# A change to a kernel

A Trainium2 kernel in raw Bass. Each change is traced through the code before it is run; then its result is given, and at the end why.

## The inputs

From the reference program:

~~~python
D_MODEL = 2048
BATCH = 1
SEQ = 512
DEPTH = 1
CHUNK = 64
WINDOW = 128
WINDOW_CHUNKS = WINDOW // CHUNK
ROPE_THETA = 10000.0
EPS = 1e-6
Q_BLOCK = 128
MASK_VALUE = -1e30
A_HEADS = 16
A_KV_HEADS = 2
A_HEAD_DIM = 64
A_WIDTH = A_HEADS * A_HEAD_DIM
B_HEADS = 8
B_Q_LORA = 512
B_KV_LORA = 256
B_NOPE = 128
B_ROPE = 64
B_V = 128
B_WIDTH = B_HEADS * B_V
MIX_WIDTH = A_WIDTH + B_WIDTH
A_Q_COLS = A_WIDTH
A_K_COLS = A_KV_HEADS * A_HEAD_DIM
A_V_COLS = A_KV_HEADS * A_HEAD_DIM
A_G_COLS = A_WIDTH
B_CQ_COLS = B_Q_LORA
B_CKV_COLS = B_KV_LORA
B_KR_COLS = B_ROPE
B_G_COLS = B_WIDTH
IN_COLS = A_Q_COLS + A_K_COLS + A_V_COLS + A_G_COLS + B_CQ_COLS + B_CKV_COLS + B_KR_COLS + B_G_COLS
kernel_name = "hybrid_swa_sink_mla_gated_block"
_drawn_inputs = setup_inputs
def setup_inputs(seed: int = 0) -> dict:
    key = jax.random.key(seed)
    ks = jax.random.split(key, 10)
    f32 = jnp.float32
    x = jax.random.normal(ks[0], (BATCH, SEQ, D_MODEL), f32)
    norm_in_w = 1.0 + 0.02 * jax.random.normal(ks[1], (D_MODEL,), f32)
    w_in = jax.random.normal(ks[2], (D_MODEL, IN_COLS), f32) * D_MODEL ** -0.5
    sinks_a = jax.random.normal(ks[3], (A_HEADS,), f32)
    q_a_norm_w = 1.0 + 0.02 * jax.random.normal(ks[4], (B_Q_LORA,), f32)
    w_q_b = jax.random.normal(ks[5], (B_Q_LORA, B_HEADS * (B_NOPE + B_ROPE)), f32) * B_Q_LORA ** -0.5
    kv_a_norm_w = 1.0 + 0.02 * jax.random.normal(ks[6], (B_KV_LORA,), f32)
    w_kv_b = jax.random.normal(ks[7], (B_KV_LORA, B_HEADS * (B_NOPE + B_V)), f32) * B_KV_LORA ** -0.5
    w_out = jax.random.normal(ks[8], (MIX_WIDTH, D_MODEL), f32) * MIX_WIDTH ** -0.5
    final_norm_w = 1.0 + 0.02 * jax.random.normal(ks[9], (D_MODEL,), f32)
    return {"x": x, "norm_in_w": norm_in_w, "w_in": w_in, "sinks_a": sinks_a,
            "q_a_norm_w": q_a_norm_w, "w_q_b": w_q_b, "kv_a_norm_w": kv_a_norm_w,
            "w_kv_b": w_kv_b, "w_out": w_out, "final_norm_w": final_norm_w}
def setup_inputs(seed=0):
    import zlib
    import numpy as np
    out = dict(_drawn_inputs(seed))
    spreads = {}
    factors = {'norm_in_w': 8.0,
     'sinks_a': 8.0,
     'q_a_norm_w': 8.0,
     'kv_a_norm_w': 8.0,
     'final_norm_w': 2.786}
    for name, (base, spread) in spreads.items():
        noise = np.random.default_rng([zlib.crc32(name.encode()), seed]).standard_normal(out[name].shape)
        drawn = base * np.exp(spread * noise) if base else spread * noise
        out[name] = __import__('jax').numpy.asarray(drawn.astype(out[name].dtype))
    for name, factor in factors.items():
        out[name] = (out[name] * factor).astype(out[name].dtype)
    return out
~~~

## The kernel

This version passes the check below. Parts that the changes do not touch are left out, as marked.

~~~python
from contextlib import ExitStack
import concourse.bass as bass
import numpy as np
from concourse import mybir
ALU = mybir.AluOpType
ACT = mybir.ActivationFunctionType
AX = mybir.AxisListType
F32 = mybir.dt.float32
F32R = mybir.dt.float32r
BF16 = mybir.dt.bfloat16
P = 128
D_MODEL, SEQ = 2048, 512
CHUNK = 64
EPS = 1e-6
MASK_VALUE = -1e30
A_HEADS, A_KV_HEADS, A_DIM = 16, 2, 64
B_HEADS, B_NOPE, B_ROPE, B_V = 8, 128, 64, 128
Q_LORA, KV_LORA = 512, 256
A_SCALE = A_DIM ** -0.5
B_SCALE = (B_NOPE + B_ROPE) ** -0.5
K_IN = D_MODEL // P
TOK = SEQ // P
A_TILES = A_HEADS * A_DIM // P
B_TILES = B_HEADS * B_V // P
MIX_TILES = A_TILES + B_TILES
CQ_T, CKV_T = Q_LORA // P, KV_LORA // P
CE = 1024
# ... lines 28 to 30 left out
KR_AT = 6
QA_LAST = 13
SPLIT_A_AT = QA0 + 14
# ... lines 34 to 37 left out
CHUNKS = WO0 + 32
RAW, HL = 2, 4
XS = 4
WARM = 14
AHEAD = 3
T_CQ, T_KR, T_QA, T_GT = 4, 8, 9, 17
T_PB = T_GT + 16
PAIRS = B_HEADS // 2
PB_TILES = 7
A_QUADS, A_CHUNKS = 4, SEQ // CHUNK
AT_SCORES = [{2: 0, 5: 1, 8: 2, 11: 3}] * 4
AT_TRANSPOSE = [{5: 0, 8: 1, 11: 2, 14: 3}] * 4
AT_PV = [{7: 0, 10: 1, 13: 2, 16: 3}] * 4
Q_SPLIT_AT, GATED_AT = 13, 1
LATENT_AT, LATENT_LOW_AT = {9: 0, 10: 1, 12: 2, 13: 3}, {10: (0,), 11: (1,), 13: (2, 3)}
B_STEPS = ("S0 F S1 L F T0 S2 F T1 S3 F T2 S4 F T3 S5 F S6 F V0 T4 S7 F T5 F T6 F T7 F").split()
B_PIECES = [((4, (0, 1)),), ((4, (2, 3)),), ((5, (0, 1)),), ((5, (2, 3)),), ((0, (0, 1)),), ((6, (0, 1)),), ((6, (2, 3)),),
            ((3, (0, 1)),), ((1, (0, 1)),), ((2, (0, 1)),), ()]
CHUNK_OF_TILE = (0, 2, 2, 0, 0, 1, 1)
TILE_ORDER = (4, 5, 0, 6, 3, 1, 2)
TILE_POS = {j: n for n, j in enumerate(TILE_ORDER)}
SPLIT = {j: n for n, j in enumerate(j for j in TILE_ORDER if j != 4)}
B_SPLITS, B_OWN_SPLITS = {4: 5, 5: 0, 6: 6, 8: 3}, [{0: (1,), 1: (2,)}, {0: (1,), 1: (2,)}, {0: (1,), 1: (2,)}, {0: (1, 2)}]
B_CHUNKS = [{2: (5,), 4: (6,), 10: (7,)}, {1: (8,), 3: (9,), 10: (10,)}, {1: (11,), 3: (12,), 10: (13,)},
            {1: (14,), 4: (15,), 6: (16,), 8: (17,), 10: (18,)}]
B_ROTARY = [{3: (0,), 4: (1, 2), 5: (3,), 6: (4,), 7: (5,)}] + [{2: (0,), 3: (1,), 4: (2, 3), 5: (4,), 6: (5,)}] * 3
B_ROTARY_FIRST, B_ROTARY_SECOND, B_ROTARY_HIGH = 8, 1, (0, 1, 1, 0)
B_TAKE = (9, 7, 7, 7)
T_BANK = (6, 6, 7, 6, 6, 6, 5, 6)
M_AT = {3: 2, 5: 3, 7: 4, 9: 5, 10: 6}
OUT_PIECES = [2, 1, 1, 1, 1, 1, 2, 2, 2, 1, 2]
def build(nc, w_stream, x_t, x_nat, gains, final_w, tables, out):
    with ExitStack() as ctx:
        def sem(name):
            return ctx.enter_context(nc.semaphore(name))
        def bank(name):
            return ctx.enter_context(nc.psum_tensor(name, [P, 512], F32))
        base = (nc.sbuf_base + 31) // 32 * 32
        place = [base]
        def at(name, shape, dt, offset):
            return nc.alloc_sbuf_tensor_at(name, shape, dt, offset=offset)
        def region(nbytes):
            start = place[0]
            place[0] += (nbytes + 31) // 32 * 32
            return start
# ... lines 83 to 85 left out
        KB = 1024
# ... lines 87 to 105 left out
        mask_b = at("mask_b", [P, SEQ], BF16, r_consts)
# ... lines 107 to 110 left out
        st_b = at("st_b", [P, 4, 4], F32, region(64))
# ... lines 112 to 114 left out
        r_rot = region(4096)
        cos_r = at("cos_r", [P, SEQ], F32, r_rot)
        sin_r = at("sin_r", [P, SEQ], F32, r_rot + 2048)
        gate_tmp = at("gate_tmp", [P, 2, SEQ], F32, r_rot)
        cos_b = [at("cos_b0", [P, SEQ], F32, r_x + 48 * KB), at("cos_b", [P, SEQ], F32, r_rot)]
        sin_b = [at("sin_b0", [P, SEQ], F32, r_x + 50 * KB), at("sin_b", [P, SEQ], F32, r_rot + 2048)]
        r_ckv = region(8192)
        ckv_hi = at("ckv_hi", [P, CKV_T, SEQ], F32R, r_ckv)
        ckv_lo = at("ckv_lo", [P, CKV_T, SEQ], F32R, r_ckv + 4096)
        fw = at("fw", [P, D_MODEL], F32, r_ckv)
        r_cq = region(8192)
        cq = at("cq", [P, CQ_T, SEQ], F32, r_cq)
        kr_hi = at("kr_hi", [P, SEQ], F32R, region(2048))
        kr_lo = at("kr_lo", [P, SEQ], F32R, region(2048))
        r_tmp = region(6144)
        t1 = at("t1", [P, SEQ], F32, r_tmp)
        t2 = at("t2", [P, SEQ], F32, r_tmp + 2048)
        t3 = at("t3", [P, SEQ], F32, r_tmp + 4096)
        t1_r, t2_r, t3_r = (at(f"t{n + 1}_r", [P, SEQ], F32R, r_tmp + 2048 * n) for n in range(3))
        r4 = region(36 * KB)
        xs = at("xs", [P, 2, CE], F32, r4)
        sq = at("sq", [P, 2, CE], F32, r4 + 8 * KB)
        sq_hi = at("sq_hi", [P, SEQ], F32R, r4 + 10 * KB)
        sq_lo = at("sq_lo", [P, SEQ], F32R, r4 + 12 * KB)
        acc = at("acc", [P, CE], F32, r4 + 16 * KB)
        ckv = at("ckv", [P, CKV_T, SEQ], F32, r4 + 20 * KB)
        v_t = at("v_t", [P, CHUNK + SEQ], F32, r4 + 24 * KB)
        qs = at("qs", [P, 2, A_CHUNKS, 2, CHUNK], F32R, r4)
        k_parts = at("k_parts", [P, 2, CHUNK + SEQ], F32R, r4 + 8 * KB)
        va = at("va", [P, A_CHUNKS, 2, A_DIM], F32R, r4 + 12 * KB + 512)
        pa = at("pa", [P, 2, 4, P], F32, r4 + 16 * KB + 512)
        o_low = at("o_low", [P, 2, 2, CHUNK], F32, r4 + 20 * KB + 512)
        pta_hi = at("pta_hi", [P, SEQ], F32R, r4 + 21 * KB + 512)
        pta_lo = at("pta_lo", [P, SEQ], F32R, r4 + 23 * KB + 512)
        k_dup = at("k_dup", [P, A_KV_HEADS, SEQ], F32, r4 + 26 * KB + 512)
        v_f = at("v_f", [P, A_CHUNKS, P], F32, r4 + 30 * KB + 512)
        qn_hi, qn_lo, kn_hi, kn_lo, qr, vb_hi, vb_lo = ([] for _ in range(7))
        for par, r in enumerate((r_x, r4)):
            for n, (kept, name) in enumerate(((qn_hi, "qn_hi"), (qn_lo, "qn_lo"), (kn_hi, "kn_hi"), (kn_lo, "kn_lo"), (qr, "qr"))):
                kept.append(at(f"{name}{par}", [P, 2, SEQ], F32R, r + 4 * KB * n))
            vb_hi.append(at(f"vb_hi{par}", [P, TOK, 2 * P], F32R, r + 20 * KB))
            vb_lo.append(at(f"vb_lo{par}", [P, TOK, 2 * P], F32R, r + 24 * KB))
        pb = at("pb", [P, 4, SEQ], F32, r4 + 28 * KB)
        m_at = [r_cq, r_x, r_x + 8 * KB, r_x + 16 * KB, r_x + 32 * KB, r_x + 40 * KB, r_x + 24 * KB, r_x + 48 * KB]
        mx_hi = [at(f"mx_hi{j}", [P, 2, SEQ], F32R, o) for j, o in enumerate(m_at)]
        mx_lo = [at(f"mx_lo{j}", [P, 2, SEQ], F32R, o + 4 * KB) for j, o in enumerate(m_at)]
        y = at("y", [P, TOK, D_MODEL], F32, r4)
        junk = at("junk", [P, SEQ], F32, r4 + 32 * KB)
        y_gained = at("y_gained", [P, SEQ], F32, r4 + 34 * KB)
        fin_t = at("fin_t", [P, 4], F32, region(16))
        HALF, BY_ACT = SEQ // 2, 896
        assert place[0] <= nc.sbuf_usable_end, place[0]
        xs_at = [xs[:, 0, :], xs[:, 1, :]] + [mixed[:, 2 * i:2 * i + 2, :].rearrange("p a b -> p (a b)") for i in range(2)]
        sq_at = [acc[:, :], sq[:, 0, :], sq[:, 1, :]] + [mixed[:, 2 * i:2 * i + 2, :].rearrange("p a b -> p (a b)") for i in range(2, 7)]
        B = [bank(f"bank{i}") for i in range(8)]
        def turned(w):
            u, n = w % 8, P * (w % 4 + 1)
            return B[T_BANK[u]][:, 0:n]
        w_landed = [sem(f"w_landed{i}") for i in range(RAW)]
        w_hi_ready, w_lo_ready, w_used = sem("w_hi_ready"), sem("w_lo_ready"), sem("w_used")
        x_landed = [sem(f"x_landed{i}") for i in range(XS)]
        x_first, x_hi_ready, x_lo_ready, x_squared, x_summed = sem("x_first"), sem("x_hi_ready"), sem("x_lo_ready"), sem("x_squared"), sem("x_summed")
        gains_landed, tables_landed, rot_landed = sem("gains_landed"), sem("tables_landed"), sem("rot_landed")
        fold_landed, kr_folded = sem("fold_landed"), sem("kr_folded")
        y0_landed, y_landed = sem("y0_landed"), sem("y_landed")
        consts_set = sem("consts_set")
        norm_hi, norm_sum, norm_total, norm_root, norm_recip = sem("norm_hi"), sem("norm_sum"), sem("norm_total"), sem("norm_root"), sem("norm_recip")
        proj_done, proj_evac, gate_evac = sem("proj_done"), sem("proj_evac"), sem("gate_evac")
        rotated, lat_scaled, lat_hi, lat_lo = sem("rotated"), sem("lat_scaled"), sem("lat_hi"), sem("lat_lo")
        v_turned, v_kept, squares = sem("v_turned"), sem("v_kept"), sem("squares")
        a_zeroed, a_q_hi, a_q_lo, a_kv_hi, a_kv_lo = sem("a_zeroed"), sem("a_q_hi"), sem("a_q_lo"), sem("a_kv_hi"), sem("a_kv_lo")
        a_scores, a_summed, a_max, a_shift, a_exp, a_recip, a_probs = sem("a_scores"), sem("a_summed"), sem("a_max"), sem("a_shift"), sem("a_exp"), sem("a_recip"), sem("a_probs")
        a_low = sem("a_low")
        a_turned, a_pt_hi, a_pt_lo, a_pv, a_out = sem("a_turned"), sem("a_pt_hi"), sem("a_pt_lo"), sem("a_pv"), sem("a_out")
        gate_silu, gated = sem("gate_silu"), sem("gated")
        cqs_split, b_hi, b_lo = sem("cqs_split"), sem("b_hi"), sem("b_lo")
        b_rot_evac, b_rot, b_rot_hi, b_rot_lo = sem("b_rot_evac"), sem("b_rot"), sem("b_rot_hi"), sem("b_rot_lo")
        b_mask, b_scores, b_max, b_exp, b_recip, b_probs = sem("b_mask"), sem("b_scores"), sem("b_max"), sem("b_exp"), sem("b_recip"), sem("b_probs")
        b_turned, b_pt_hi, b_pt_lo, b_pv, b_out = sem("b_turned"), sem("b_pt_hi"), sem("b_pt_lo"), sem("b_pv"), sem("b_out")
        m_hi, m_lo, m_lo_pool = sem("m_hi"), sem("m_lo"), sem("m_lo_pool")
        o_done, o_evac, o_squared, o_gained, o_sum, o_total, o_root = sem("o_done"), sem("o_evac"), sem("o_squared"), sem("o_gained"), sem("o_sum"), sem("o_total"), sem("o_root")
        o_recip, o_scaled, o_scaled_act, stored = sem("o_recip"), sem("o_scaled"), sem("o_scaled_act"), sem("stored")
        block = ctx.enter_context(nc.Block())
        @block.sync
        def _(sp):
            for j in range(8):
                if j >= RAW:
                    sp.wait_ge(w_lo_ready, j - 1)
                sp.dma_start(w_raw[:, j % RAW, :], w_stream[j, :, :]).then_inc(w_landed[j % RAW], 16)
                if j >= XS:
# ... lines 205 to 223 left out
        def _(pool):
            def low_part(c, s):
                pool.wait_ge(w_hi_ready, c + 1)
                pool.tensor_tensor(w_lo[:, s % HL, :], w_raw[:, s % RAW, :], w_hi[:, s % HL, :].bitcast(F32), ALU.subtract)\
                    .then_inc(w_lo_ready, 1)
            def b_tile_low(p, j):
                n, par = 6 * p + SPLIT[j], p % 2
                pool.wait_ge(b_hi, n + 1)
                src = b_tmp[:, n % 2, :]
                if j in (1, 2):
                    dst, hi = vb_lo[par][:, 2 * j - 2:2 * j, :], vb_hi[par][:, 2 * j - 2:2 * j, :]
                    src = src.rearrange("p (a b) -> p a b", a=2)
                else:
                    dst, hi = (kn_lo, kn_hi) if j in (0, 3) else (qn_lo, qn_hi)
                    dst, hi = dst[par][:, j in (3, 6), :], hi[par][:, j in (3, 6), :]
                pool.tensor_tensor(dst, src, hi.bitcast(F32), ALU.subtract).then_inc(b_lo, 1)
            def mixed_low(j):
                pool.wait_ge(m_hi, j + 1)
                if j == 6:
                    pool.wait_ge(b_lo, 6 * PAIRS)
                pool.tensor_tensor(mx_lo[j][:, :, :], mixed[:, 2 * j:2 * j + 2, :], mx_hi[j][:, :, :].bitcast(F32), ALU.subtract)\
                    .then_inc(m_lo_pool, 1)
# ... lines 246 to 292 left out
        def _(act):
            def high_part(c, s):
                act.wait_ge(w_landed[s % RAW], 8 * (c - s % RAW) + 16)
                if not isinstance(c, int) or c >= HL:
                    act.wait_ge(w_used, c - (HL - 1))
                act.activation(w_hi[:, s % HL, :], w_raw[:, s % RAW, :], ACT.Copy).then_inc(w_hi_ready, 1)
            def x_high(j):
                act.wait_ge(x_landed[j % XS], 16 * (j // XS + 1))
                for h in range(2):
                    k = 2 * j + h
                    ins = act.activation(x_hi[:, k, :], xs_at[j % XS][:, SEQ * h:SEQ * h + SEQ], ACT.Copy, scale=g_in[:, k:k + 1])
                    if k == 0:
                        ins.then_inc(x_first, 1)
                ins.then_inc(x_hi_ready, 1)
            def x_square(j):
                act.activation(sq_at[j], xs_at[j % XS], ACT.Square).then_inc(x_squared, 1)
            act.dma_start(gain[:, :], gains[:, :]).then_inc(gains_landed, 16)
            act.dma_start(ident[:, :], tables[:, 0:P]).then_inc(tables_landed, 16)
            def preload(func):
                act.activation(preloaded[:, :], eps[:, :], func)
# ... lines 313 to 324 left out
            def root(n, total, width):
                act.wait_ge(norm_total, n)
                act.wait_ge(consts_set, 1)
                act.activation(t2[:, :], total, ACT.Sqrt, bias=eps[:, :], scale=1.0 / width).then_inc(norm_root, 1)
            def a_split_k(t):
                act.wait_ge(a_scores, 4 * t)
                act.activation(k_parts[:, 0, CHUNK:], k_dup[:, t // 2, :], ACT.Copy).then_inc(a_kv_hi, 1)
            def a_split_v(t):
                act.wait_ge(a_pv, 4 * t + 1)
                g = t // 2
                act.activation(va[:, :, 0, :], v_f[:, :, 64 * g:64 * g + 64], ACT.Copy).then_inc(a_kv_hi, 1)
            def a_split_q(t):
                act.wait_ge(a_scores, 4 * t)
                for e in range(2):
                    h = slice(64 * e, 64 * e + 64)
                    act.activation(qs[h, :, :, e, :], mixed[h, 2 * t:2 * t + 2, :].rearrange("p m (c q) -> p m c q", q=CHUNK), ACT.Copy)\
                        .then_inc(a_q_hi, 1)
            for c in range(GT0):
# ... lines 343 to 362 left out
                if c == QA0 + 4:
# ... lines 364 to 366 left out
                    act.wait_ge(lat_scaled, 1)
                    act.activation(ckv_hi[:, :, :], ckv[:, :, :], ACT.Copy).then_inc(lat_hi, 1)
            def a_exps(t, u):
                slot = u % 2
                act.wait_ge(a_shift, A_QUADS * t + u + 1)
                st = st_a[:, slot, :, :]
                for k in range(4):
                    act.activation(B[4][:, P * k:P * k + P], pa[:, slot, k, :], ACT.Exp,
                                   bias=st[:, 1, k:k + 1], scale=A_SCALE, accum_out=st[:, 3, k:k + 1])
                act.activation(st[:, 4, :], st[:, 2, :], ACT.Exp).then_inc(a_exp, 1)
            def a_pt_high(t, u):
                act.wait_ge(a_turned, A_QUADS * t + u + 3)
                act.wait_ge(a_pv, A_QUADS * t + u + 1)
                act.activation(pta_hi[:, :], B[6][:, :], ACT.Copy).then_inc(a_pt_hi, 1)
            def a_low_halves(t, i):
                act.wait_ge(a_pv, A_QUADS * t + i + 2)
                by_head = B[7][:, :].rearrange("p (c m e q) -> p e m c q", c=2, m=2, e=2)
                act.activation(o_low[0:64, :, :, :], by_head[64:128, 0], ACT.Copy)
                act.activation(o_low[64:128, :, :, :], by_head[0:64, 1], ACT.Copy).then_inc(a_low, 1)
            for t in range(4):
                for hf in range(17):
# ... lines 388 to 401 left out
                    if hf in LATENT_AT and t == 3:
                        act.wait_ge(w_used, GT0 + 28)
                        k = LATENT_AT[hf]
                        act.activation(cqs_hi[:, k, :], cq[:, k, :], ACT.Copy).then_inc(cqs_split, 1)
                    if hf == 12 and t == 3:
                        act.wait_ge(w_used, GT0 + 30)
# ... lines 408 to 411 left out
                for ct in range(4):
                    act.wait_ge(gate_evac, 4 * t + (TOK + ct + 1))
                    dst = gate_tmp[:, ct, :] if ct < 2 else mixed[:, 2 * t + A_TILES + ct - 2, :]
                    act.activation(dst, dst, ACT.Silu).then_inc(gate_silu, 1)
            def b_rotary_high(p, h):
                own = slice(64 * h, 64 * h + 64)
                act.wait_ge(b_rot, p + 1)
                act.activation(qr[p % 2][own, h, :], t3[own, :], ACT.Copy, scale=B_SCALE).then_inc(b_rot_hi, 1)
            def b_tile_high(p, j):
                idx, n = PB_TILES * p + TILE_POS[j], 6 * p + SPLIT[j]
                par, bk = p % 2, B[idx % 4]
                scale = B_SCALE if j >= 5 else 1.0
                act.wait_ge(proj_done, T_PB + idx + 1)
                if p > 0:
                    act.wait_ge(b_lo, n - 1)
                    act.activation(b_tmp[:, n % 2, :], bk[:, :], ACT.Copy, scale=scale)
                if j in (1, 2):
                    dst, src = vb_hi[par][:, 2 * j - 2:2 * j, :], bk[:, :].rearrange("p (a b) -> p a b", a=2)
                else:
                    dst, src = {0: kn_hi, 3: kn_hi, 5: qn_hi, 6: qn_hi}[j][par][:, {0: 0, 3: 1, 5: 0, 6: 1}[j], :], bk[:, :]
                act.activation(dst, src, ACT.Copy, scale=scale).then_inc(b_hi, 1)
            def b_expo(w):
                u = w % 8
                n = P * (u % 4 + 1)
                act.wait_ge(b_max, w + 1)
                act.activation(B[4 + u % 2][:, 0:n], B[4 + u % 2][:, 0:n], ACT.Exp, bias=st_b[:, u % 4, 0:1], scale=-1.0,
                               accum_out=st_b[:, u % 4, 2:3]).then_inc(b_exp, 1)
            def b_pt_high(w):
                i = w % 4
                act.wait_ge(b_turned, w + 5)
                if i == 0:
                    act.wait_ge(b_pv, w // 4 + 1)
                act.activation(ptb_hi[:, 0:i + 1, P * i:P * i + P], turned(w).rearrange("p (a b) -> p a b", a=i + 1),
                               ACT.Copy).then_inc(b_pt_hi, 1)
            def mixed_high(j):
                if j == 0:
                    act.wait_ge(lat_lo, 2 + CQ_T)
                elif j < 3:
                    act.wait_ge(b_scores, 24)
                elif j == 3 or j == 6:
                    act.wait_ge(b_pv, 7)
# ... lines 453 to 456 left out
                if j >= 4:
                    act.wait_ge(b_out, 2 * (j - 4) + 3)
                act.activation(mx_hi[j][:, :, :], mixed[:, 2 * j:2 * j + 2, :], ACT.Copy).then_inc(m_hi, 1)
            act.wait_ge(w_used, PB0)
            b_tile_high(0, 5)
# ... lines 462 to 506 left out
            def out_squares(n):
                for t in range(TOK):
                    act.wait_ge(o_evac, 4 * n + (t + 5))
                    act.wait_ge(o_squared, 4 * n + (t + 1))
                    act.activation(junk[:, :], y[:, t, bass.ds(SEQ * n, SEQ)], ACT.Square, accum_out=sumsq[:, t, bass.ds(n, 1)]).then_inc(o_squared, 1)
# ... lines 512 to 523 left out
            for t in range(TOK - 1):
# ... lines 525 to 530 left out
                act.wait_ge(o_gained, 8 + t + 1)
                act.activation(y[:, t, 0:CE], y[:, t, 0:CE], ACT.Copy, scale=fin[:, t, 2:3]).then_inc(o_scaled_act, 1)
            act.wait_ge(o_evac, 12 + 3 + 5)
            act.wait_ge(o_squared, 12 + 3 + 1)
# ... lines 535 to 542 left out
            act.wait_ge(o_gained, 12)
            act.activation(y[:, 3, 0:BY_ACT], y[:, 3, 0:BY_ACT], ACT.Copy, scale=fin[:, 3, 2:3]).then_inc(o_scaled_act, 1)
            act.wait_ge(o_scaled_act, 4)
            act.dma_start(out[0, P * 3:, 0:BY_ACT], y[:, 3, 0:BY_ACT]).then_inc(stored, 16)
        @block.vector
        def _(dve):
# ... lines 549 to 558 left out
            def w_low(c):
                dve.wait_ge(w_hi_ready, c + 1)
                dve.tensor_tensor(w_lo[:, c % HL, :], w_raw[:, c % RAW, :], w_hi[:, c % HL, :].bitcast(F32), ALU.subtract).then_inc(w_lo_ready, 1)
            def x_sum(i):
                dve.wait_ge(x_squared, i + 1)
                if i >= 2:
                    dve.wait_ge(x_summed, i - 1)
                dve.tensor_tensor(acc[:, :], acc[:, :], sq_at[i], ALU.add).then_inc(x_summed, 1)
            for j in range(8):
                w_low(j)
# ... lines 569 to 583 left out
            def halves(total, hi, lo, n):
                dve.wait_ge(norm_hi, 2 * n - 1)
                dve.tensor_copy(hi[:, :], total).then_inc(norm_hi, 1)
                dve.wait_ge(norm_hi, 2 * n)
                return dve.tensor_tensor(lo[:, :], total, hi[:, :].bitcast(F32), ALU.subtract)
            dve.tensor_tensor(t1[:, :], acc[:, 0:SEQ], acc[:, SEQ:CE], ALU.add).then_inc(norm_hi, 1)
            halves(t1[:, :], t2_r, t3_r, 1).then_inc(norm_sum, 1)
            dve.wait_ge(norm_root, 1)
# ... lines 592 to 596 left out
            def rotate_terms(src, cos, sin, count, evac=proj_evac):
                dve.tensor_tensor(t1[:, :], src[:, :], cos[:, :], ALU.mult)
                for q in range(4):
                    o = q ^ 1
                    ins = dve.tensor_tensor(t2[32 * q:32 * q + 32, :], src[32 * o:32 * o + 32, :], sin[32 * q:32 * q + 32, :], ALU.mult)
                ins.then_inc(evac, 1)
                dve.wait_ge(evac, count)
# ... lines 604 to 649 left out
            dve.wait_ge(lat_scaled, 2)
            dve.tensor_tensor(t3[:, :], t1[:, :], t2[:, :], ALU.add).then_inc(norm_hi, 1)
            dve.wait_ge(fold_landed, 16)
            dve.wait_ge(norm_total, 3)
            dve.tensor_copy(fold_r[:, :], fold[:, :])
            halves(t3[:, :], t1_r, t2_r, 4).then_inc(rotated, 1)
            dve.wait_ge(kr_folded, 1)
            dve.tensor_copy(kr_hi[:, :], B[5][:, :]).then_inc(lat_hi, 1)
            dve.wait_ge(lat_hi, 2)
            dve.tensor_tensor(kr_lo[:, :], B[5][:, :], kr_hi[:, :].bitcast(F32), ALU.subtract).then_inc(lat_lo, 1)
            dve.wait_ge(norm_total, 3)
            dve.wait_ge(lat_lo, 1)
            dve.memset(k_parts[:, :, 0:CHUNK].bitcast(F32), 0.0).then_inc(a_zeroed, 1)
            dve.sem_inc(gate_evac, 4)
            def turn_queries(m):
                dve.wait_ge(proj_done, T_QA + 1 + m)
                dve.wait_ge(rotated, 2 + m)
                rotate_terms(B[m], cos_r, sin_r, T_QA + 1 + m)
                dve.tensor_tensor(mixed[:, m, :], t1[:, :], t2[:, :], ALU.add).then_inc(rotated, 1)
            def a_maxima(t, u):
                slot, n = u % 2, A_QUADS * t + u
# ... lines 671 to 685 left out
                dve.scalar_tensor_tensor(out=st[:, 1, :], in0=st[:, 0, :], scalar=-A_SCALE, op0=ALU.mult,
                                         in1=neg_sinks[:, of_quad], op1=ALU.min).then_inc(a_max, 1)
                dve.wait_ge(a_max, 2 * n + 2)
                dve.tensor_tensor(st[:, 2, :], st[:, 1, :], sinks[:, of_quad], ALU.add).then_inc(a_shift, 1)
            def a_normalise(t, u):
                slot, n = u % 2, A_QUADS * t + u
                st = st_a[:, slot, :, :]
                dve.wait_ge(a_exp, n + 1)
                dve.tensor_tensor(st[:, 5, :], st[:, 3, :], st[:, 4, :], ALU.add).then_inc(a_recip, 1)
                dve.wait_ge(a_recip, 2 * n + 1)
                dve.reciprocal(st[:, 5, :], st[:, 5, :]).then_inc(a_recip, 1)
                dve.wait_ge(a_recip, 2 * n + 2)
                dve.tensor_tensor(pa[:, slot, :, :], B[4][:, :].rearrange("p (a b) -> p a b", a=4), st[:, 5, :].unsqueeze(2).to_broadcast([P, 4, P]), ALU.mult)\
                    .then_inc(a_probs, 1)
            def a_pt_low(t, u):
                dve.wait_ge(a_pt_hi, A_QUADS * t + u + 1)
                dve.tensor_tensor(pta_lo[:, :], B[6][:, :], pta_hi[:, :].bitcast(F32), ALU.subtract).then_inc(a_pt_lo, 1)
            def a_take(t, i):
                dve.wait_ge(a_low, A_QUADS * t + i + 1)
                by_head = B[7][:, :].rearrange("p (c m e q) -> p e m c q", c=2, m=2, e=2)
                for e in range(2):
                    h = slice(64 * e, 64 * e + 64)
                    out_e = mixed[h, bass.ds(2 * t, 2), P * i:P * i + P].rearrange("p m (c q) -> p m c q", c=2)
                    ins = dve.tensor_tensor(out_e, by_head[h, e], o_low[h, :, :, :], ALU.add)
                ins.then_inc(a_out, 1)
            def a_split_k(t):
                dve.wait_ge(a_kv_hi, t + 1)
                dve.tensor_tensor(k_parts[:, 1, CHUNK:], k_dup[:, t // 2, :], k_parts[:, 0, CHUNK:].bitcast(F32), ALU.subtract).then_inc(a_kv_lo, 1)
            def a_split_v(t):
                dve.wait_ge(a_kv_hi, t + 2)
                g = t // 2
                dve.tensor_tensor(va[:, :, 1, :], v_f[:, :, 64 * g:64 * g + 64], va[:, :, 0, :].bitcast(F32), ALU.subtract)\
                    .then_inc(a_kv_lo, 1)
            def a_split_q(t):
                for e in range(2):
                    h, o = slice(64 * e, 64 * e + 64), slice(64 - 64 * e, 128 - 64 * e)
                    dve.wait_ge(a_q_hi, 2 * t + e + 1)
                    ins = dve.tensor_tensor(qs[o, :, :, e, :], mixed[h, 2 * t:2 * t + 2, :].rearrange("p m (c q) -> p m c q", q=CHUNK),
                                            qs[h, :, :, e, :].bitcast(F32), ALU.subtract)
                ins.then_inc(a_q_lo, 1)
            def gate(t):
                for ct in range(2):
                    dve.wait_ge(gate_silu, 4 * t + ct + 1)
                    dve.wait_ge(a_out, 4 * t + 5)
                    dve.tensor_tensor(mixed[:, 2 * t + ct, :], mixed[:, 2 * t + ct, :], gate_tmp[:, ct, :], ALU.mult).then_inc(gated, 1)
# ... lines 731 to 736 left out
            for t in range(4):
# ... lines 738 to 761 left out
                for ct in range(4):
# ... lines 763 to 765 left out
                    dst = gate_tmp[:, ct, :] if ct < 2 else mixed[:, 2 * t + A_TILES + ct - 2, :]
                    dve.tensor_tensor(dst, B[ct][:, :], rstd[:, :], ALU.mult).then_inc(gate_evac, 1)
                    if ct == 1:
                        a_take(t, AT_PV[t][16])
            def b_rotary(p, part):
                bk, own = B[(PB_TILES * p + TILE_POS[4]) % 4], min(p, 1)
                if part == 0:
                    dve.wait_ge(proj_done, T_PB + PB_TILES * p + TILE_POS[4] + 1)
                    dve.wait_ge(rot_landed, 32 * own + 32)
                    if p > 0:
                        dve.wait_ge(b_rot_lo, 2 * p)
                if part < 4:
                    o = part ^ 1
                    dve.tensor_tensor(t2[32 * part:32 * part + 32, :], bk[32 * o:32 * o + 32, :], sin_b[own][32 * part:32 * part + 32, :], ALU.mult)
                elif part == 4:
                    dve.tensor_tensor(t1[:, :], bk[:, :], cos_b[own][:, :], ALU.mult).then_inc(b_rot_evac, 1)
                else:
                    dve.wait_ge(b_rot_evac, p + 1)
                    dve.tensor_tensor(t3[:, :], t1[:, :], t2[:, :], ALU.add).then_inc(b_rot, 1)
            def b_tile_low(j):
                par, bk = 0, B[TILE_POS[j] % 4]
# ... lines 787 to 794 left out
                else:
                    dst, hi, src = kn_lo[par][:, j // 3, :], kn_hi[par][:, j // 3, :], bk[:, :]
                dve.tensor_tensor(dst, src, hi.bitcast(F32), ALU.subtract).then_inc(b_lo, 1)
            def b_rotary_low(p, h):
                own, other = slice(64 * h, 64 * h + 64), slice(64 - 64 * h, 128 - 64 * h)
                dve.wait_ge(b_rot_hi, 2 * p + h + 1)
                dve.scalar_tensor_tensor(out=qr[p % 2][other, h, :], in0=t3[own, :], scalar=B_SCALE, op0=ALU.mult,
                                         in1=qr[p % 2][own, h, :].bitcast(F32), op1=ALU.subtract).then_inc(b_rot_lo, 1)
            def b_maxima(w):
                u = w % 8
                n = P * (u % 4 + 1)
                dve.wait_ge(b_scores, w + 1)
                sc = B[4 + u % 2][:, 0:n]
                dve.tensor_tensor_reduce(sc, sc, mask_b[:, SEQ - n:], -1.0, 3e38, ALU.add, ALU.min, st_b[:, u % 4, 0:1]).then_inc(b_max, 1)
            def b_normalise(w):
                u = w % 8
                n = P * (u % 4 + 1)
                dve.wait_ge(b_exp, w + 1)
                dve.reciprocal(st_b[:, u % 4, 3:4], st_b[:, u % 4, 2:3]).then_inc(b_recip, 1)
                dve.wait_ge(b_recip, w + 1)
                dve.wait_ge(b_turned, w + 1)
                dve.tensor_scalar(pb[:, u % 4, 0:n], B[4 + u % 2][:, 0:n], st_b[:, u % 4, 3:4], None, ALU.mult).then_inc(b_probs, 1)
            def b_pt_low(w):
                i = w % 4
                dve.wait_ge(b_pt_hi, w + 1)
                dve.tensor_tensor(ptb_lo[:, 0:i + 1, P * i:P * i + P], turned(w).rearrange("p (a b) -> p a b", a=i + 1),
                                  ptb_hi[:, 0:i + 1, P * i:P * i + P].bitcast(F32), ALU.subtract).then_inc(b_pt_lo, 1)
            def b_take(head):
                dve.wait_ge(b_pv, head + 2)
                m = mixed[:, A_TILES + head, :]
                dve.tensor_tensor(m, B[7][:, :], m, ALU.mult).then_inc(b_out, 1)
            dve.memset(mask_b[:, :], 0.0).then_inc(b_mask, 1)
            dve.wait_ge(b_mask, 1)
            dve.memset(mask_b[0:CHUNK, SEQ - CHUNK:], MASK_VALUE).then_inc(b_mask, 1)
            for part in range(6):
                b_rotary(0, part)
            dve.wait_ge(b_mask, 2)
            b_tile_low(5)
            b_rotary_low(0, 0)
            b_tile_low(0)
            b_rotary_low(0, 1)
            for j in (6, 3):
                b_tile_low(j)
            dve.wait_ge(gate_silu, 16)
            for p in range(PAIRS):
                f, late = 0, None
                for step in B_STEPS:
# ... lines 842 to 883 left out
            def residual(n, t):
                dve.wait_ge(o_done, 4 * n + (t + 1))
                ys = y[:, t, bass.ds(SEQ * n, SEQ)]
                dve.tensor_tensor(ys, B[t][:, :], ys, ALU.add).then_inc(o_evac, 1)
            for t in range(TOK):
                residual(0, t)
# ... lines 890 to 906 left out
            dve.wait_ge(o_total, 1)
            dve.tensor_scalar(fin_t[:, 2:3], fin[:, 3, 0:1], 1.0 / D_MODEL, EPS, ALU.mult, ALU.add).then_inc(o_sum, 1)
            dve.wait_ge(o_done, 16)
            for h in range(2):
                ys = y[:, 3, 3 * SEQ + HALF * h:3 * SEQ + HALF * h + HALF]
                dve.tensor_tensor(ys, B[3][:, HALF * h:HALF * h + HALF], ys, ALU.add).then_inc(o_evac, 1)
            dve.wait_ge(o_evac, 12 + 3 + 6)
            dve.scalar_tensor_tensor(out=junk[:, HALF:], in0=ys, scalar=1.0, op0=ALU.mult, in1=ys, op1=ALU.mult, accum_out=fin_t[:, 1:2])\
# ... lines 915 to 926 left out
        def _(pe):
            def three(dst, ah, al, bh, bl, start, stop, frees_chunk=False):
                ins = pe.matmul(dst, ah, bh, start=start, stop=False)
                if frees_chunk:
                    ins.then_inc(w_used, int(frees_chunk))
                pe.matmul(dst, al, bh, start=False, stop=False)
                return pe.matmul(dst, ah, bl, start=False, stop=stop)
            def columns(s, banks, tiles, ks, frees_chunk, width=SEQ):
                for ct in tiles:
                    for n, k in enumerate(ks):
                        o = width * n + P * ct
                        ins = three(B[banks[ct]][:, :], w_hi[:, s % HL, o:o + P], w_lo[:, s % HL, o:o + P],
                                    x_hi[:, k, :], x_lo[:, k, :], k == 0, k == K_IN - 1, frees_chunk and ct == tiles[0] and n == 0)
                    if ks[-1] == K_IN - 1:
                        ins.then_inc(proj_done, 1)
            def rotary_key(half):
                for n in range(8):
                    k, both = 8 * half + n, w_hi[:, (KR0 + half) % HL, P * n:P * n + P]
                    ins = pe.matmul(B[4][:, :], both, x_hi[:, k, :], start=k == 0, stop=False)
                    if n == 0:
                        ins.then_inc(w_used, 1)
                    ins = pe.matmul(B[4][:, :], both, x_lo[:, k, :], start=False, stop=k == K_IN - 1)
                if half == 1:
                    ins.then_inc(proj_done, 1)
# ... lines 951 to 982 left out
            pe.wait_ge(consts_set, 2)
            def added(bk, table, hi, lo):
                pe.matmul(bk[:, :], table[:, :], hi[:, :], start=True, stop=False)
                return pe.matmul(bk[:, :], table[:, :], lo[:, :], start=False, stop=True)
            pe.wait_ge(norm_sum, 1)
            added(B[7], ones_r, t2_r, t3_r).then_inc(norm_total, 1)
            for s in range(8):
                pe.wait_ge(w_lo_ready, CQ0 + s + 1)
# ... lines 991 to 994 left out
            for s in range(QA_LAST):
# ... lines 996 to 1003 left out
                for ct in range(4):
                    if s == 7 and ct == 2:
                        pe.wait_ge(rotated, 2)
                        pe.wait_ge(norm_root, 3)
                        added(B[5], fold_r, t1_r, t2_r).then_inc(kr_folded, 1)
                    if s == 8 and ct == 1:
                        pe.wait_ge(lat_lo, 2)
# ... lines 1011 to 1017 left out
                if s == 3:
# ... lines 1019 to 1023 left out
                    pe.wait_ge(norm_sum, 2)
                    added(B[4], ones_r, t1_r, t2_r).then_inc(norm_total, 1)
                    pe.wait_ge(norm_sum, 3)
                    added(B[5], ones_r, sq_hi, sq_lo).then_inc(norm_total, 1)
            for ct in range(4):
                for s in range(QA_LAST, 16):
# ... lines 1030 to 1034 left out
            def a_score(t, u):
                if t > 0 or u > 0:
                    pe.wait_ge(a_probs, A_QUADS * t + u)
                else:
                    pe.wait_ge(proj_evac, T_QA + 6)
                for c in range(2):
                    keys = slice(CHUNK * (2 * u + c), CHUNK * (2 * u + c) + P)
                    by_part = B[4 + c][:, :].rearrange("p (l m b) -> p l m b", l=2, m=2)
                    for m in range(2):
                        q = qs[:, m, 2 * u + c, :, :].rearrange("p e q -> p (e q)")
                        ins = pe.matmul(by_part[:, :, m, :], q, k_parts[:, :, keys], start=m == 0, stop=m == 1)
                ins.then_inc(a_scores, 1)
            def a_transpose(t, u):
                slot = u % 2
                pe.wait_ge(a_probs, A_QUADS * t + u + 1)
                pe.wait_ge(a_pt_lo, A_QUADS * t + u + 1)
                if t == 0 and u == 0:
                    pe.wait_ge(proj_evac, T_QA + 7)
                for k in range(4):
                    ins = pe.transpose(B[6][:, P * k:P * k + P], pa[:, slot, k, :], ident[:, :])
                ins.then_inc(a_turned, 1)
            def a_product(t, i):
                pe.wait_ge(a_pt_lo, A_QUADS * t + i + 2)
                pe.wait_ge(a_out, A_QUADS * t + i + 1)
                if t == 0 and i == 0:
                    pe.wait_ge(proj_evac, T_QA + 8)
                if i == 0:
                    pe.wait_ge(a_kv_lo, t // 2 * 2 + 2)
                for c in range(2):
                    v, of_chunk = va[:, 2 * i + c, :, :].rearrange("p a b -> p (a b)"), slice(2 * P * c, 2 * P * c + 2 * P)
                    pe.matmul(B[7][:, of_chunk], v, pta_hi[:, of_chunk], start=c == 0, stop=False)
                    ins = pe.matmul(B[7][:, of_chunk], v, pta_lo[:, of_chunk], start=False, stop=c == 1)
                ins.then_inc(a_pv, 1)
# ... lines 1068 to 1086 left out
            def bank_free(idx):
                if idx < 4:
                    pe.wait_ge(gate_evac, 4 * 4 + idx + 1)
                    return
                p, pos = divmod(idx - 4, PB_TILES)
                j = TILE_ORDER[pos]
                if j == 4:
                    pe.wait_ge(b_rot_evac, p + 1)
                elif p == 0:
                    pe.wait_ge(b_lo, SPLIT[j] + 1)
                else:
                    pe.wait_ge(b_hi, 6 * p + SPLIT[j] + 1)
# ... lines 1099 to 1126 left out
            def b_score(w):
                h, i, par = w % 8 // 4, w % 4, w // 8 % 2
                n = P * (i + 1)
                if w >= 2:
                    pe.wait_ge(b_probs, w - 1)
                if w % 8 == 1 and w > 1:
                    pe.wait_ge(b_pt_lo, w - 1)
                if i == 0:
                    pe.wait_ge(b_rot_lo, 2 * (w // 8) + h + 1)
                    pe.wait_ge(b_lo, 6 * (w // 8) + (2, 4)[h])
                dst = B[4 + w % 2][:, 0:n]
                q = slice(P * i, P * i + P)
                pe.matmul(dst, qr[par][:, h, q], kr_hi[:, 0:n], start=True, stop=False)
                pe.matmul(dst, qr[par][:, h, q], kr_lo[:, 0:n], start=False, stop=False)
                three(dst, qn_hi[par][:, h, q], qn_lo[par][:, h, q], kn_hi[par][:, h, 0:n], kn_lo[par][:, h, 0:n], False, True).then_inc(b_scores, 1)
            def b_transpose(w):
                pe.wait_ge(b_probs, w + 1)
                if T_BANK[w % 8] == 5:
                    pe.wait_ge(b_probs, w + 2)
                elif T_BANK[w % 8] == 7:
                    pe.wait_ge(b_out, w // 4 + 1)
                    pe.wait_ge(a_out, 17)
                elif w > 0 and T_BANK[(w - 1) % 8] != 6:
                    pe.wait_ge(b_pt_lo, w)
                else:
# ... lines 1152 to 1155 left out
            def b_product(head):
                h, par = head % 2, head // 2 % 2
                pe.wait_ge(b_pt_lo, 4 * head + 5)
                pe.wait_ge(b_out, head + 1)
                if head % 2 == 0:
                    pe.wait_ge(b_lo, 6 * (head // 2) + 6)
                for kt in range(TOK):
                    v = slice(P * h, P * h + P)
                    ins = three(B[7][:, P * kt:SEQ], vb_hi[par][:, kt, v], vb_lo[par][:, kt, v],
                                ptb_hi[:, kt, P * kt:SEQ], ptb_lo[:, kt, P * kt:SEQ], kt == 0, kt == TOK - 1)
                ins.then_inc(b_pv, 1)
            def mixed_split(s):
                if s < 7:
                    pe.wait_ge(m_lo_pool, s + 1)
                else:
                    pe.wait_ge(m_lo, 1)
            def out_rows(n, s, t, frees_chunk):
                slot = (WO0 + s) % HL
                for kk in range(2):
                    ins = three(B[t][:, :], mx_hi[s][:, kk, P * t:P * t + P], mx_lo[s][:, kk, P * t:P * t + P],
                                w_hi[:, slot, SEQ * kk:SEQ * kk + SEQ], w_lo[:, slot, SEQ * kk:SEQ * kk + SEQ],
                                s == 0 and kk == 0, s == 7 and kk == 1, frees_chunk and kk == 0)
                if s == 7:
                    ins.then_inc(o_done, 1)
# ... lines 1180 to 1209 left out
            def out_chunks(n, chunks):
                for s in chunks:
                    pe.wait_ge(w_lo_ready, 8 * n + (WO0 + s + 1))
                    mixed_split(s)
                    for t in range(TOK):
                        if s == 0:
                            pe.wait_ge(o_evac, 4 * n + (t + 1))
                        out_rows(n, s, t, t == 0)
# ... lines 1218 to 1226 left out
def laid_out_weights(w_in, w_q_b, w_kv_b, w_out):
    def cols(*parts):
        return np.concatenate(parts, axis=1)
    def chunked(w, ks):
        k, c = w.shape
        return w.reshape(k // (P * ks), ks, P, c).transpose(0, 2, 1, 3).reshape(-1, P, ks * c)
# ... lines 1233 to 1249 left out
        qr = chunked(q[:, h, B_NOPE:].reshape(Q_LORA, -1), 4)
# ... lines 1251 to 1256 left out
def rotary_tables():
    half = A_DIM // 2
    inv_freq = np.float32(1) / (np.float32(10000.0) ** (np.arange(0, A_DIM, 2, dtype=np.float32) / np.float32(A_DIM)))
    ang = np.arange(SEQ, dtype=np.float32)[None, :] * inv_freq.astype(np.float32)[:, None]
    cos, sin = np.cos(ang.astype(np.float64)), np.sin(ang.astype(np.float64))
    assert half == 32 and A_DIM == B_ROPE
    cos = np.concatenate([cos] * 4, axis=0)
    sin = np.concatenate([-sin, sin] * 2, axis=0)
    fold = np.tile(np.eye(P // 2), (2, 2))
    return np.ascontiguousarray(np.concatenate([np.eye(P), cos, sin, fold], axis=1).astype(np.float32))
def kernel(x, norm_in_w, w_in, sinks_a, q_a_norm_w, w_q_b, kv_a_norm_w, w_kv_b, w_out, final_norm_w):
# ... lines 1268 to 1282 left out
    args = [nc.dram_tensor(name, a.shape, mybir.dt.from_np(a.dtype), kind="ExternalInput").ap() for name, a in arrays.items()]
    args.append(nc.dram_tensor("out", (1, SEQ, D_MODEL), F32, kind="ExternalOutput").ap())
# ... lines 1285 to 1288 left out
~~~

## The check

Each version is built for the chip and then run in the instruction-level simulator with its race detector on. The run must end, and the outputs must be finite and agree with the reference within bounds. A version can fail by a data race, a semaphore race, a deadlock, NaN or inf, wrong values, a read of memory that it has not written, or a refusal by the build. The simulator fills memory that was never written with NaN and refuses most reads of bytes that still belong to an earlier tile.

## Change 1, to the kernel above

~~~diff
--- before.py
+++ after.py
@@ -124,8 +124,8 @@
         fw = at("fw", [P, D_MODEL], F32, r_ckv)
         r_cq = region(8192)
         cq = at("cq", [P, CQ_T, SEQ], F32, r_cq)
-        kr_hi = at("kr_hi", [P, SEQ], F32R, region(2048))
-        kr_lo = at("kr_lo", [P, SEQ], F32R, region(2048))
+        kr_parts = at("kr_parts", [P, 2, SEQ], F32R, region(4096))
+        kr_hi, kr_lo = kr_parts[:, 0, :], kr_parts[:, 1, :]
         r_tmp = region(6144)
         t1 = at("t1", [P, SEQ], F32, r_tmp)
         t2 = at("t2", [P, SEQ], F32, r_tmp + 2048)
@@ -148,12 +148,14 @@
         pta_lo = at("pta_lo", [P, SEQ], F32R, r4 + 23 * KB + 512)
         k_dup = at("k_dup", [P, A_KV_HEADS, SEQ], F32, r4 + 26 * KB + 512)
         v_f = at("v_f", [P, A_CHUNKS, P], F32, r4 + 30 * KB + 512)
-        qn_hi, qn_lo, kn_hi, kn_lo, qr, vb_hi, vb_lo = ([] for _ in range(7))
+        qn_hi, qn_lo, kn_parts, qr, vb_hi, vb_lo = ([] for _ in range(6))
         for par, r in enumerate((r_x, r4)):
-            for n, (kept, name) in enumerate(((qn_hi, "qn_hi"), (qn_lo, "qn_lo"), (kn_hi, "kn_hi"), (kn_lo, "kn_lo"), (qr, "qr"))):
+            for n, (kept, name) in ((0, (qn_hi, "qn_hi")), (1, (qn_lo, "qn_lo")), (4, (qr, "qr"))):
                 kept.append(at(f"{name}{par}", [P, 2, SEQ], F32R, r + 4 * KB * n))
+            kn_parts.append(at(f"kn_parts{par}", [P, 2, 2, SEQ], F32R, r + 8 * KB))
             vb_hi.append(at(f"vb_hi{par}", [P, TOK, 2 * P], F32R, r + 20 * KB))
             vb_lo.append(at(f"vb_lo{par}", [P, TOK, 2 * P], F32R, r + 24 * KB))
+        kn_hi, kn_lo = ([parts[:, n, :, :] for parts in kn_parts] for n in range(2))
         pb = at("pb", [P, 4, SEQ], F32, r4 + 28 * KB)
         m_at = [r_cq, r_x, r_x + 8 * KB, r_x + 16 * KB, r_x + 32 * KB, r_x + 40 * KB, r_x + 24 * KB, r_x + 48 * KB]
         mx_hi = [at(f"mx_hi{j}", [P, 2, SEQ], F32R, o) for j, o in enumerate(m_at)]
@@ -162,6 +164,7 @@
         junk = at("junk", [P, SEQ], F32, r4 + 32 * KB)
         y_gained = at("y_gained", [P, SEQ], F32, r4 + 34 * KB)
         fin_t = at("fin_t", [P, 4], F32, region(16))
+        low_scores = at("low_scores", [P, P], F32, region(512))
         HALF, BY_ACT = SEQ // 2, 896
         assert place[0] <= nc.sbuf_usable_end, place[0]
         xs_at = [xs[:, 0, :], xs[:, 1, :]] + [mixed[:, 2 * i:2 * i + 2, :].rearrange("p a b -> p (a b)") for i in range(2)]
@@ -189,6 +192,7 @@
         gate_silu, gated = sem("gate_silu"), sem("gated")
         cqs_split, b_hi, b_lo = sem("cqs_split"), sem("b_hi"), sem("b_lo")
         b_rot_evac, b_rot, b_rot_hi, b_rot_lo = sem("b_rot_evac"), sem("b_rot"), sem("b_rot_hi"), sem("b_rot_lo")
+        b_low_kept = sem("b_low_kept")
         b_mask, b_scores, b_max, b_exp, b_recip, b_probs = sem("b_mask"), sem("b_scores"), sem("b_max"), sem("b_exp"), sem("b_recip"), sem("b_probs")
         b_turned, b_pt_hi, b_pt_lo, b_pv, b_out = sem("b_turned"), sem("b_pt_hi"), sem("b_pt_lo"), sem("b_pv"), sem("b_out")
         m_hi, m_lo, m_lo_pool = sem("m_hi"), sem("m_lo"), sem("m_lo_pool")
@@ -433,6 +437,13 @@
             def b_expo(w):
                 u = w % 8
                 n = P * (u % 4 + 1)
+                if u % 4 == 0:
+                    if w == 0:
+                        act.wait_ge(b_mask, 3)
+                    act.wait_ge(b_scores, w + 1)
+                    low = B[4 + u % 2][:, P:2 * P]
+                    act.activation(low_scores[:, 0:CHUNK], low[:, 0:CHUNK], ACT.Copy).then_inc(b_low_kept, 1)
+                    act.activation(low_scores[CHUNK:, CHUNK:], low[CHUNK:, CHUNK:], ACT.Copy).then_inc(b_low_kept, 1)
                 act.wait_ge(b_max, w + 1)
                 act.activation(B[4 + u % 2][:, 0:n], B[4 + u % 2][:, 0:n], ACT.Exp, bias=st_b[:, u % 4, 0:1], scale=-1.0,
                                accum_out=st_b[:, u % 4, 2:3]).then_inc(b_exp, 1)
@@ -804,8 +815,11 @@
                 u = w % 8
                 n = P * (u % 4 + 1)
                 dve.wait_ge(b_scores, w + 1)
-                sc = B[4 + u % 2][:, 0:n]
-                dve.tensor_tensor_reduce(sc, sc, mask_b[:, SEQ - n:], -1.0, 3e38, ALU.add, ALU.min, st_b[:, u % 4, 0:1]).then_inc(b_max, 1)
+                sc, added = B[4 + u % 2][:, 0:n], mask_b[:, SEQ - n:]
+                if u % 4 == 0:
+                    dve.wait_ge(b_low_kept, w // 2 + 2)
+                    added = low_scores[:, :]
+                dve.tensor_tensor_reduce(sc, sc, added, -1.0, 3e38, ALU.add, ALU.min, st_b[:, u % 4, 0:1]).then_inc(b_max, 1)
             def b_normalise(w):
                 u = w % 8
                 n = P * (u % 4 + 1)
@@ -826,6 +840,7 @@
             dve.memset(mask_b[:, :], 0.0).then_inc(b_mask, 1)
             dve.wait_ge(b_mask, 1)
             dve.memset(mask_b[0:CHUNK, SEQ - CHUNK:], MASK_VALUE).then_inc(b_mask, 1)
+            dve.memset(low_scores[0:CHUNK, CHUNK:], MASK_VALUE).then_inc(b_mask, 1)
             for part in range(6):
                 b_rotary(0, part)
             dve.wait_ge(b_mask, 2)
@@ -1136,6 +1151,12 @@
                     pe.wait_ge(b_lo, 6 * (w // 8) + (2, 4)[h])
                 dst = B[4 + w % 2][:, 0:n]
                 q = slice(P * i, P * i + P)
+                if i == 0:
+                    by_part = B[4 + w % 2][:, 0:2 * P].rearrange("p (l k) -> p l k", l=2)
+                    pe.matmul(by_part, qr[par][:, h, q], kr_parts[:, :, 0:P], start=True, stop=False)
+                    pe.matmul(by_part, qn_hi[par][:, h, q], kn_parts[par][:, :, h, 0:P], start=False, stop=False)
+                    pe.matmul(dst, qn_lo[par][:, h, q], kn_hi[par][:, h, 0:P], start=False, stop=True).then_inc(b_scores, 1)
+                    return
                 pe.matmul(dst, qr[par][:, h, q], kr_hi[:, 0:n], start=True, stop=False)
                 pe.matmul(dst, qr[par][:, h, q], kr_lo[:, 0:n], start=False, stop=False)
                 three(dst, qn_hi[par][:, h, q], qn_lo[par][:, h, q], kn_hi[par][:, h, 0:n], kn_lo[par][:, h, 0:n], False, True).then_inc(b_scores, 1)
~~~

### Trace

1. Hunks in order.
- `kr_parts` [P,2,SEQ] F32R in one 4096-byte region; `kr_hi`, `kr_lo` become views of it.
- `kn_parts{par}` [P,2,2,SEQ] at `r + 8 * KB`; `kn_hi`, `kn_lo` become lists of views; `qn_hi`, `qn_lo`, `qr` keep n = 0, 1, 4.
- `low_scores` [P,P] F32, 512 new bytes.
- Semaphore `b_low_kept`.
- `b_expo`: for `u % 4 == 0`, two ACT copies from bank 4 columns 128:256 to `low_scores`.
- `b_maxima`: for those w, a wait on `b_low_kept`, and `low_scores` replaces the mask.
- A third DVE memset, incrementing `b_mask`.
- `b_score`, i == 0: three matmuls in place of five, over 256 columns of bank 4.

2. Addresses. The two old `kr` regions were 2048 bytes each, already a multiple of 32, so `kr_parts[:, 0, :]` and `[:, 1, :]` lie where they lay. In `kn_parts`, index 1 is the part, with a stride of 2*512*4 = 4096 bytes: high at r + 8 KB, low at r + 12 KB, the old n = 2 and n = 3. `qr` stays at r + 16 KB. The generator that makes `kn_hi, kn_lo` runs its list comprehension at once for each n, so n = 0 gives high and n = 1 gives low. Aliases through `r_x`, `r4` and `m_at` therefore meet the same bytes. Views are indexed again elsewhere in this kernel (`st[:, 1, k:k + 1]`, `xs_at[...][:, ...]`), so `kn_hi[par][:, j // 3, :]` is an ordinary use.

3. Is the sum of products preserved? Before, for i = 0: qr·kr_hi, qr·kr_lo, qn_hi·kn_hi, qn_lo·kn_hi, qn_hi·kn_lo. Now `by_part` puts qr·kr_hi + qn_hi·kn_hi in columns 0:128 and qr·kr_lo + qn_hi·kn_lo in 128:256. The third matmul adds qn_lo·kn_hi to 0:128. All five terms remain, split over two halves. Shapes: moving [P,2,128], output [P,2,128], 256 fp32 columns inside one bank.

4. Accumulation bits. The first matmul has `start=True`; the Trainium skill's PSUM page says this clears the bits of the whole 2 KiB bank in the written quadrants and then sets those of the outputs. Columns 0:256 are set, so the second matmul adds over both halves and the third over 0:128. The low half never gets `stop=True`. The same page says `last_mm` has no observable effect, and `a_product` likewise gives `stop` only to its second chunk while its readers take the whole bank.

5. Who may still use bank 4 when 256 columns are written? For w = 4, `b_probs >= 3` means that w = 2, the previous occupant, has been normalised. For w = 8, `b_probs >= 7` covers w = 6. For w = 28, `b_probs >= 27` covers w = 26. `turned(w)` uses banks 5, 6 and 7 only. For w = 0 the last earlier user is the A section; `a_transpose(3, 3)` on the same PE queue waited `a_probs >= 16`, after the DVE reads of bank 4. Bank and tenant order hold.

6. Operands ready for the first new matmul? It reads `kr_parts[:, :, 0:P]` and `qr`; the second reads `qn_hi` and both `kn` parts. All waits precede the branch: `b_rot_lo` and `b_lo >= 6 * (w // 8) + (2, 4)[h]`. SPLIT orders tiles 5, 0, 6, 3, 1, 2, so two low parts cover qn and kn of head 0, and four cover head 1. `kr_lo` is covered by the earlier PE wait `lat_lo, 2`. The strided read for h = 0 skips the h = 1 rows that ACT and DVE (pair 0) or ACT and Pool (later pairs) may be writing. Closed.

7. Does `low_scores` have unwritten bytes? The first copy writes all 128 rows, columns 0:64. The second writes rows 64:128, columns 64:128. The memset writes rows 0:64, columns 64:128. The three cover everything. The old mask for n = 128 was `mask_b[:, 384:512]` with rows 0:64 of columns 448:512 at -1e30: local columns 64:128, the same quarter. Elsewhere it added 0; now the low half is added. In the masked quarter the missing low part vanishes beside -1e30.

8. Operand rules. `tensor_tensor_reduce` takes `sc` from PSUM and `low_scores` from SBUF, one PSUM tensor input as the skill's PSUM page requires; both start at partition 0. The ACT copies start at partition 0 or 64 with matching input. F32 everywhere.

9. Semaphore values. Each w that is a multiple of 4 adds two to `b_low_kept`. The DVE wait is w // 2 + 2: w = 0 needs 2, w = 4 needs 4, w = 16 needs 10, w = 28 needs 16. Those are the totals after both copies. The increments come from ACT alone, a strict FIFO.

10. Can the third memset meet `b_mask >= 2` in place of the second? Both are DVE instructions of one FIFO queue, so the second's increment comes first. The reader of the third's bytes is the DVE in `b_maxima(0)`; ACT waits `b_mask >= 3` before its copies, and the DVE waits on those copies, so the memset is ordered before that read through ACT.

11. Overwrites. ACT writes `low_scores` for w = 4 after `b_expo(0)` waited `b_max >= 1`, hence after the DVE read for w = 0. Bank 4 for one w: PE finishes, ACT copies, DVE rewrites after `b_low_kept`, ACT runs exp after `b_max`. No two engines meet in the bank. The next PE write waits on `b_probs`, later than all of these.

12. A new cycle? `b_maxima(w)` now needs ACT to have reached `b_expo(w)`. Something ACT waits on beforehand must not come after `b_maxima(w)` on the DVE. For w = 4, a preceding `b_pt_high(2)` needs `b_turned`, thus `b_probs` of w = 2, which `b_score(4)` already demands. `b_tile_high` waits on PE and Pool; `b_rotary_high` on `b_rot`, from rotary pieces. For `mixed_high`, `b_out` comes from `b_take`. The step bodies on ACT (462 to 506) and DVE (842 to 883), and part of `mixed_high`, are left out, so the call order is not fully shown; `B_STEPS` gives T2 before S4, and no cycle appears in the printed lines.

13. Space: 512 more bytes behind an assert; left-out regions keep the total from being formed. One more semaphore comes out of the 256 on the core, of which some are reserved.

14. Weighing. Values, coverage, counts and bank order all close. The riskiest new access is the DVE read of `low_scores`, closed by `dve.wait_ge(b_low_kept, w // 2 + 2)` with ACT's `b_mask` wait behind it. The residue is the unseen call order on ACT and DVE, which could only hang. The forecast is a pass.

Verdict before the run: it passes the check (chance of passing: 83 in 100).

### Result

The version passed the check.

## Why change 1 passed

A near version read memory that it had not written, or went out of bounds:

~~~text
RuntimeError: Attempt to read data for sbuf tensor kr_parts_88 (id: 45) accessed memory that's potentially conflicting with
  - kr_hi_86 (line 78, 
~~~

From that version to this one:

~~~diff
--- before.py
+++ after.py
@@ -125,8 +125,6 @@
         r_cq = region(8192)
         cq = at("cq", [P, CQ_T, SEQ], F32, r_cq)
-        r_kr = region(4096)
-        kr_hi = at("kr_hi", [P, SEQ], F32R, r_kr)
-        kr_lo = at("kr_lo", [P, SEQ], F32R, r_kr + 2048)
-        kr_parts = at("kr_parts", [P, 2, SEQ], F32R, r_kr)
+        kr_parts = at("kr_parts", [P, 2, SEQ], F32R, region(4096))
+        kr_hi, kr_lo = kr_parts[:, 0, :], kr_parts[:, 1, :]
         r_tmp = region(6144)
         t1 = at("t1", [P, SEQ], F32, r_tmp)
@@ -151,11 +149,12 @@
         k_dup = at("k_dup", [P, A_KV_HEADS, SEQ], F32, r4 + 26 * KB + 512)
         v_f = at("v_f", [P, A_CHUNKS, P], F32, r4 + 30 * KB + 512)
-        qn_hi, qn_lo, kn_hi, kn_lo, qr, vb_hi, vb_lo, kn_parts = ([] for _ in range(8))
+        qn_hi, qn_lo, kn_parts, qr, vb_hi, vb_lo = ([] for _ in range(6))
         for par, r in enumerate((r_x, r4)):
-            for n, (kept, name) in enumerate(((qn_hi, "qn_hi"), (qn_lo, "qn_lo"), (kn_hi, "kn_hi"), (kn_lo, "kn_lo"), (qr, "qr"))):
+            for n, (kept, name) in ((0, (qn_hi, "qn_hi")), (1, (qn_lo, "qn_lo")), (4, (qr, "qr"))):
                 kept.append(at(f"{name}{par}", [P, 2, SEQ], F32R, r + 4 * KB * n))
             kn_parts.append(at(f"kn_parts{par}", [P, 2, 2, SEQ], F32R, r + 8 * KB))
             vb_hi.append(at(f"vb_hi{par}", [P, TOK, 2 * P], F32R, r + 20 * KB))
             vb_lo.append(at(f"vb_lo{par}", [P, TOK, 2 * P], F32R, r + 24 * KB))
+        kn_hi, kn_lo = ([parts[:, n, :, :] for parts in kn_parts] for n in range(2))
         pb = at("pb", [P, 4, SEQ], F32, r4 + 28 * KB)
         m_at = [r_cq, r_x, r_x + 8 * KB, r_x + 16 * KB, r_x + 32 * KB, r_x + 40 * KB, r_x + 24 * KB, r_x + 48 * KB]
~~~

The easiest place to break was the new PE operand `kr_parts[:, :, 0:P]`. It reads the high and low key parts in one matmul, but DVE writes them through `kr_hi[:, :]` and `kr_lo[:, :]`. The passing version has one allocation, `kr_parts = at("kr_parts", [P, 2, SEQ], F32R, region(4096))`, and the line `kr_hi, kr_lo = kr_parts[:, 0, :], kr_parts[:, 1, :]`. Writes through the views are therefore writes to `kr_parts`.

The near version allocated `kr_hi`, `kr_lo` and `kr_parts` separately over `r_kr`, at the same bytes. Its message says the read of `kr_parts_88` met memory "potentially conflicting with" `kr_hi_86`: the bytes still belonged to the earlier tensor. The rule comes from the message and the stated check: ownership follows the allocated tensor, not the address alone. The reading access is likely the i == 0 matmul; the message does not name it.

`kn_parts` had the same double allocation beside `kn_hi` and `kn_lo`; the passing version makes those views as well. The near run stopped at `kr_parts`, so a `kn_parts` refusal is not run. On a chip both layouts give the same addresses, so harm there is not shown.

The other new buffer, `low_scores`, is filled under its own name by two ACT copies and one memset, and DVE waits `b_low_kept, w // 2 + 2`.

The trace in hindsight. Steps 2, 6 and 7 carried the forecast: the two parts are views, their writers precede the reads, and `low_scores` is fully covered. Step 2 argued from addresses and "Aliases" and never stated that tensor ownership decides; step 14 ranked `low_scores` riskiest, while the near version broke at `kr_parts`.

Step 12 is false in "`b_tile_high` waits on PE and Pool". Its `b_lo` wait also counts DVE increments: at p = 1, n = 6 it needs 5, and DVE's `b_tile_low` for tiles 5, 0, 6, 3 gives four, all before the `PAIRS` loop. The fifth, for tile 1, is made in lines left out, so the printed lines alone do not exclude a cycle there; the pass does, for the simulator.

Steps 6 and 12 leaned on left-out lines (other `lat_lo` increments, call order). The pass settles the hang doubt for the simulator only.

To carry over. When one instruction is made to read two formerly separate buffers as one, check that the writers use views of the tensor being read, and not separate allocations at the same address.
